# A change to a kernel

A Trainium2 kernel in raw Bass. Each change is traced through the code before it is run; then its result is given, and at the end why.

## The inputs

From the reference program:

~~~python
D_MODEL = 1024
BATCH = 1
SEQ = 256
DEPTH = 2
ATTN_WIDTH = D_MODEL // 2
HEAD_DIM = 64
N_ATTN_HEADS = ATTN_WIDTH // HEAD_DIM
DILATED_PATTERNS = ((128, 1), (512, 4), (2048, 16))
REL_BUCKETS = 32
REL_MAX_DISTANCE = 1024
SSM_WIDTH = D_MODEL - ATTN_WIDTH
SSM_GROUP = 16
SSM_GROUPS = SSM_WIDTH // SSM_GROUP
SSM_STATE = 64
STEP_MIN = 1e-3
STEP_MAX = 1e-1
PEER_HEADS = 8
PEER_KEYS = 128
PEER_EXPERTS = PEER_KEYS * PEER_KEYS
PEER_QUERY_DIM = 128
PEER_TOPK = 16
PEER_CHUNK = 128
EPS = 1e-6
NEG_INF = -1e30
kernel_name = "hybrid_dilated_attn_s5_peer_encoder"
_drawn_inputs = setup_inputs
def setup_inputs(seed: int = 0) -> dict:
    key = jax.random.key(seed)
    ks = jax.random.split(key, 24)
    f32 = jnp.float32
    def nrm(k, shape, scale):
        return jax.random.normal(k, shape, f32) * scale
    mix_in = 3 * ATTN_WIDTH + SSM_WIDTH
    ssm_shape = (DEPTH, 2, SSM_GROUPS, SSM_STATE)
    return {
        "x": nrm(ks[0], (BATCH, SEQ, D_MODEL), 1.0),
        "w_in": nrm(ks[1], (DEPTH, D_MODEL, mix_in), D_MODEL ** -0.5),
        "w_out": nrm(ks[2], (DEPTH, D_MODEL, D_MODEL), D_MODEL ** -0.5),
        "rel_bias": nrm(ks[3], (REL_BUCKETS, N_ATTN_HEADS), 0.5),
        "g_attn": 1.0 + nrm(ks[4], (DEPTH, ATTN_WIDTH), 0.05),
        "g_ssm": 1.0 + nrm(ks[5], (DEPTH, SSM_WIDTH), 0.05),
        "norm_mix": 1.0 + nrm(ks[6], (DEPTH, D_MODEL), 0.05),
        "norm_ffn": 1.0 + nrm(ks[7], (DEPTH, D_MODEL), 0.05),
        "lam_re": -0.5 + nrm(ks[8], ssm_shape, 0.01),
        "lam_im": math.pi * jnp.arange(SSM_STATE, dtype=f32) + nrm(ks[9], ssm_shape, 0.01),
        "log_step": jax.random.uniform(ks[10], (DEPTH, 2, SSM_GROUPS), f32,
                                       minval=math.log(STEP_MIN), maxval=math.log(STEP_MAX)),
        "b_re": nrm(ks[11], (DEPTH, 2, SSM_GROUPS, SSM_STATE, SSM_GROUP), (2 * SSM_GROUP) ** -0.5),
        "b_im": nrm(ks[12], (DEPTH, 2, SSM_GROUPS, SSM_STATE, SSM_GROUP), (2 * SSM_GROUP) ** -0.5),
        "c_re": nrm(ks[13], (DEPTH, 2, SSM_GROUPS, SSM_GROUP, SSM_STATE), (2 * SSM_STATE) ** -0.5),
        "c_im": nrm(ks[14], (DEPTH, 2, SSM_GROUPS, SSM_GROUP, SSM_STATE), (2 * SSM_STATE) ** -0.5),
        "d_skip": nrm(ks[15], (DEPTH, SSM_WIDTH), 1.0),
        "w_glu": nrm(ks[16], (DEPTH, SSM_WIDTH, 2 * SSM_WIDTH), SSM_WIDTH ** -0.5),
        "w_query": nrm(ks[17], (DEPTH, D_MODEL, PEER_HEADS * PEER_QUERY_DIM), D_MODEL ** -0.5),
        "sub_keys": nrm(ks[18], (DEPTH, 2, PEER_HEADS, PEER_KEYS, PEER_QUERY_DIM // 2),
                         (PEER_QUERY_DIM // 2) ** -0.5),
        "expert_u": nrm(ks[19], (DEPTH, PEER_EXPERTS, D_MODEL), D_MODEL ** -0.5),
        "expert_v": nrm(ks[20], (DEPTH, PEER_EXPERTS, D_MODEL), PEER_HEADS ** -0.5),
        "norm_final": 1.0 + nrm(ks[21], (D_MODEL,), 0.05),
    }
def setup_inputs(seed=0):
    import zlib
    import numpy as np
    out = dict(_drawn_inputs(seed))
    spreads = {}
    factors = {}
    for name, (base, spread) in spreads.items():
        noise = np.random.default_rng([zlib.crc32(name.encode()), seed]).standard_normal(out[name].shape)
        drawn = base * np.exp(spread * noise) if base else spread * noise
        out[name] = __import__('jax').numpy.asarray(drawn.astype(out[name].dtype))
    for name, factor in factors.items():
        out[name] = (out[name] * factor).astype(out[name].dtype)
    return out
~~~

## The kernel

This version passes the check below. Parts that the changes do not touch are left out, as marked.

~~~python
import concourse.bass as bass
from concourse import mybir
from contextlib import ExitStack
F32 = mybir.dt.float32
F32R = mybir.dt.float32r
U32 = mybir.dt.uint32
ALU = mybir.AluOpType
ACT = mybir.ActivationFunctionType
AX = mybir.AxisListType
P = 128
D = 1024
S = 256
DEPTH = 2
AW = 512
HD = 64
NH = 8
NQ = 4
DC = D // P
TT = S // P
NT = 8
# ... lines 21 to 25 left out
ROUND = 12582912.0
# ... lines 27 to 34 left out
TOEP = 2 * S
# ... lines 36 to 39 left out
SLOTS = 6
# ... lines 41 to 59 left out
def encoder(nc, x, w_in, w_out, w_glu, w_query, keys, expert_u, expert_v, rel_bias, gains,
            norm_final, ssm_par, ssm_b, ssm_c, consts, bucket_rows, out):
    ctx = ExitStack()
    with ctx:
        def sb(name, shape, dt=F32):
            return ctx.enter_context(nc.sbuf_tensor(name, shape, dt))
        def sem(name):
            return ctx.enter_context(nc.semaphore(name))
        cst = sb("cst", [P, NCONST])
        ident, antiident, iota = cst[:, 0:P], cst[:, P:2 * P], cst[:, 2 * P:3 * P]
        steps_ab = cst[:, 3 * P:3 * P + 32]
        iota16 = cst[:, 2 * P:2 * P + TOPK]
        gain = sb("gain", [P, 28])
        g_mix, g_ffn, g_cat, d_skip = gain[:, 0:8], gain[:, 8:16], gain[:, 16:24], gain[:, 24:28]
        tiny = sb("tiny", [P, 5])
        eps_c, half_pi_c, one_c, quarter_c, half_c = (tiny[:, i:i + 1] for i in range(5))
# ... lines 76 to 99 left out
        arena = sb("arena", [P, PK * S])
        gates = arena[:, :].rearrange("p (c t) -> p c t", t=S)
        at = [0]
        def take(words):
            at[0] += words
            assert at[0] <= PK * S
            return arena[:, at[0] - words:at[0]]
        xs_f = take(TT * D)
        xs = xs_f.rearrange("p (a n) -> p a n", a=TT)
        angle = take(NQ * NT * 32).rearrange("p (n j) -> p n j", j=32)
        par = take(3 * 32).rearrange("p (k n) -> p k n", k=3)
        sm = take(24 * 32).rearrange("p (k n) -> p k n", k=24)
        PAR_READ = -(-at[0] // S)
        c_low_f = take(3 * 2 * NT * 32)
        c_half = [f.rearrange("p (j n m) -> p j n m", j=3, n=2 * NT) for f in (c_low_f, side[:, :])]
        bias_at = at[0]
        bias_f = take(NH * 3 * P)
        bias = bias_f.rearrange("p (h n) -> p h n", h=NH)
# ... lines 118 to 121 left out
        raw_at = at[0]
# ... lines 123 to 126 left out
        attn_f = take(TT * AW)
        attn = attn_f.rearrange("p (a n) -> p a n", a=TT)
        C_RAW = NQ * NT * 2 * 32
        C_TMP = 2 * 2 * NT * 32
# ... lines 131 to 134 left out
        turn_f = take(SLOTS * 2 * S)
        state = turn_f.rearrange("p (s r t) -> p s r t", s=SLOTS, r=2)
        turn2 = take(2 * 2 * S).rearrange("p (s r t) -> p s r t", s=2, r=2)
# ... lines 138 to 144 left out
        w_out_sb = arena[:, big:big + DC * D].rearrange("p (k n) -> p k n", k=DC)
        xn = arena[:, big + DC * D:big + DC * D + TT * D].rearrange("p (a n) -> p a n", a=TT)
        GFIN_READ = -(-(at[0] + D) // S)
# ... lines 148 to 158 stand in the diff
        hT_f = take(DC * S)
        hT = hT_f.rearrange("p (k t) -> p k t", k=DC)
        mixn = hT_f.rearrange("p (a n) -> p a n", a=TT)
        wq_slot = [f.rearrange("p (k n) -> p k n", k=DC) for f in (attn_f, slots)]
        key_slot = v_sb
        at[0] = big
        assert big + DC * D + TT * D >= EARLY * S
# ... lines 166 to 185 left out
        assert at[0] <= stat_end - 32
        xb = xs
        gfin = b_f[:, 0:D]
        rows_sb = sel_T[0:33, 0:2, :].rearrange("p k t -> p (k t)")
# ... lines 190 to 205 stand in the diff
            return sum(n % NT not in DVE_TILES for n in range(m))
        ps = ctx.enter_context(nc.psum_tensor("ps", [P, 8, 512], F32))
        toep_d = nc.dram_tensor("toep_scratch", [NH, TOEP], F32, kind="Internal")
        x_d = nc.dram_tensor("x_scratch", [P, TT * D], F32, kind="Internal")
        s_const = sem("s_const")
        s_memset = sem("s_memset")
        s_xin = sem("s_xin")
        s_rel = sem("s_rel")
        s_relones = sem("s_relones")
        s_toep_mm = sem("s_toep_mm")
        s_toep_sb = sem("s_toep_sb")
        s_toep_d = sem("s_toep_d")
        s_gain = sem("s_gain")
        s_par = sem("s_par")
        s_bias = sem("s_bias")
        s_layer = sem("s_layer")
        s_xsum = sem("s_xsum")
        s_rms = sem("s_rms")
        s_rstd = sem("s_rstd")
        s_xn = sem("s_xn")
        s_tr = sem("s_tr")
        s_hT = sem("s_hT")
# ... lines 228 to 230 left out
        s_coef = sem("s_coef")
        s_w_free = sem("s_w_free")
        s_w_u = sem("s_w_u")
        s_w_qk = sem("s_w_qk")
# ... lines 235 to 240 stand in the diff
        s_v_sb = sem("s_v_sb")
        s_turns = sem("s_turns")
        s_turn_read = sem("s_turn_read")
        s_tab = sem("s_tab")
        s_c = sem("s_c")
# ... lines 246 to 314 left out
        def over(ap, n):
            return ap.unsqueeze(1).broadcast_to([ap.shape[0], n, ap.shape[1]])
        @block.sync
        def _(sp):
            sp.dma_start(par, ssm_par[0:1, :, :, :].rearrange("o p k n -> (o p) k n")).then_inc(s_par, 16)
# ... lines 320 to 325 stand in the diff
            overlap = bass.AP(toep_d, 0, [[1, P], [TOEP, NH], [1, 3 * P]])
            def load_u(l, c, s):
# ... lines 328 to 336 left out
            def load_c(l, at_raw):
                sp.dma_start(arena[:, at_raw:at_raw + C_RAW].rearrange("p (q w) -> p q w", q=NQ),
                             ssm_c[bass.ds(l * NQ, NQ), :, :].rearrange("q p w -> p q w")).then_inc(s_c_ld, 16)
            def load_b(it, half):
                sp.wait_ge(s_bu, NT * it + 4 + 4 * half)
                n = NT * P
                sp.dma_start(b_f[:, half * n:(half + 1) * n],
                             ssm_b[bass.ds(it, 1), :, half * n:(half + 1) * n].rearrange("o p n -> (o p) n"))\
                    .then_inc(s_b_ld[half], 16)
            def first_load(l, part):
                if part == 0:
                    load_w(l * NQ, 3, 1, s_w_u)
                elif part == 1:
                    load_w(l * NQ, 0, 2, s_w_qk)
                elif part == 2:
                    load_w(l * NQ, 2, 1, s_w_v)
# ... lines 353 to 360 stand in the diff
            def layer(l, more):
                sp.wait_ge(s_layer, 1 + l)
                with sp.Fori(0, NQ - 1) as q:
# ... lines 364 to 430 left out
                sp.dma_start(h_raw, hT).then_inc(s_hraw, 16)
# ... lines 432 to 468 left out
                load_c(l + 1 if more else l, raw_at)
                with sp.Fori(0, (WIDE - WIDE_AHEAD - 2) // 2 - 1) as i:
                    late_loads(i + 1)
                for c in range(PK - WIDE_AHEAD, PK):
                    next_v(c, c % 2)
                if not more:
# ... lines 475 to 483 stand in the diff
            for a in range(TT):
                sp.wait_ge(s_fin, a + 1)
                sp.dma_start(out[a * P:(a + 1) * P, :], xn[:, a, :]).then_inc(s_out, 16)
# ... lines 487 to 495 stand in the diff
                for c in range(DC):
                    m = pe.transpose(ps[:, 2 * a + c // 4, (c % 4) * P:(c % 4 + 1) * P],
                                     src[:, a, c * P:(c + 1) * P], ident)
                    if c % 4 == 3:
                        m.then_inc(sem_done, 1)
# ... lines 501 to 509 stand in the diff
                def project(q, kind, lo, hi):
                    it = l * NQ + q
# ... lines 512 to 532 left out
                def b_pair(q, p):
                    it, half = l * NQ + q, p // 2
                    if p % 2 == 0:
                        pe.wait_ge(s_b_ld[half], 16 * (it + 1))
# ... lines 537 to 546 left out
                def c_product(q, n, j, src):
                    k, o = n % 4, n // 4 * S
                    kind, part = ((0, 0), (2, 1), (1, 1), (2, 0))[j]
                    return pe.matmul(ps[32 * k:32 * k + 32, 7, o:o + S], c_of(q, kind, n), src[:, part, :],
                                     start=(j == 0), stop=(j == 3))
                def c_pair(q, p):
                    it = l * NQ + q
                    if p == 0:
                        pe.wait_ge(s_ysum, 1 + it)
                        pe.wait_ge(s_c, 2 * l + q // 2 + 1)
# ... lines 557 to 613 left out
                def attention(q, s, late):
                    if (s, late) == (0, True):
                        if q == 0:
                            pe.wait_ge(s_bias, 16 * (l + 1))
# ... lines 618 to 631 left out
                pe.wait_ge(s_hT, (2 * l + 1) * 4)
# ... lines 633 to 707 left out
                def first_query(a):
                    pe.wait_ge(s_hT, (2 * l + 1) * 4 + 2 * a + 2)
# ... lines 710 to 842 left out
                with pe.Fori(0, (WIDE - WIDE_AHEAD) // 4) as i:
                    for j in range(4):
                        c = i * 4 + j + WIDE_AT
                        down(c, j % 2)
                        pe.wait_ge(s_pre_late, l * WIDE + i * 4 + j + 1)
# ... lines 848 to 853 stand in the diff
            AHEAD_HALF = (0, 1, 0, 1, 0, 1, 0, 1)
            def fenced(func=ACT.Copy):
                act.activation(fence[0:1, 0:1], fence[0:1, 1:2], func)
            def table_of(func):
                act.drain()
                act.activation(fence[0:1, 0:1], fence[0:1, 1:2], func)
            def step_sizes(l):
                act.wait_ge(s_par, 16 * (l + 1))
                act.activation(sm[:, 0, :], par[:, 2, :], ACT.Exp).then_inc(s_p1, 1)
            def step_powers(l):
                act.wait_ge(s_p2, l + 1)
                act.activation(sm[:, 3, :], sm[:, 2, :], ACT.Exp)
                act.activation(sm[:, 9, :], sm[:, 7, :], ACT.Sin, scale=TWO_PI_BELOW)
                act.activation(sm[:, 8, :], sm[:, 7, :], ACT.Abs)
                act.drain()
                act.activation(sm[:, 10, :], sm[:, 8, :], ACT.Sin, scale=-TWO_PI_BELOW, bias=half_pi_c)\
# ... lines 870 to 891 stand in the diff
                    both = tab[:, :, tiles, :].rearrange("p s n t -> p s (n t)")
# ... lines 893 to 898 left out
                    act.activation(both[:, 0, :], ps[:, TURN_BANK, :], ACT.Abs, bias=quarter_c).then_inc(s_turn_read, 1)
# ... lines 900 to 902 left out
                    act.activation(both, both, ACT.Sin, scale=-TWO_PI_BELOW, bias=half_pi_c).then_inc(s_tab, 1)
# ... lines 904 to 910 left out
                def copy_qk(q):
                    act.wait_ge(s_proj, 3 + 3 * (l * NQ + q) + 2)
                    act.activation(qT, ps[:, 1, 0:S], ACT.Copy, scale=HD ** -0.5)
                    act.activation(kT, ps[:, 1, S:2 * S], ACT.Copy).then_inc(s_qk_sb, 1)
# ... lines 915 to 919 left out
                def exps(q, head):
                    act.wait_ge(s_max, (l * NQ + q) * 2 + head + 1)
                    for a in range(TT):
                        s = 2 * head + a
                        m = act.activation(probs[:, s, :], ps[:, SCORE_BANK[head], a * S:(a + 1) * S], ACT.Exp,
                                           bias=stat[:, 8 + s:9 + s], accum_out=stat[:, 12 + s:13 + s])
# ... lines 926 to 930 left out
                def gelu_y(q):
# ... lines 932 to 934 left out
                    act.activation(yT[:, q, :], ysum[:, 1, :], ACT.Gelu).then_inc(s_yT, 1)
                angles(0)
                copy_u(0)
                angles(1)
# ... lines 939 to 945 stand in the diff
                    if more:
# ... lines 947 to 966 left out
                act.activation(stat[:, 20:22], stat[:, 16:18], ACT.Sqrt, bias=eps_c, scale=1.0 / AW)\
                    .then_inc(s_rms, 1)
# ... lines 969 to 978 left out
                act.activation(stat[:, 22:24], stat[:, 18:20], ACT.Sqrt, bias=eps_c, scale=1.0 / AW)\
                    .then_inc(s_rms, 1)
                def high_u(c, s, nth):
                    act.wait_ge(s_u_ld[s], 16 * (l * U_LD[s] + WIDE_LD[s] + nth + 1))
                    act.wait_ge(s_u_mm, 2 + l * PK + c - 1)
                    act.activation(u_hl[s][:, 0, :, :], u_raw[s][:, :, :], ACT.Copy).then_inc(s_u_hi, 1)
                def high_early(c, k, nth, free=True):
# ... lines 986 to 991 left out
                    act.activation(early_hl[k][:, 0, :, :], early_raw[k].rearrange("p (k n) -> p k n", k=DC),
                                   ACT.Copy).then_inc(s_u_hi, 1)
# ... lines 994 to 997 left out
                for a in range(TT):
# ... lines 999 to 1001 left out
                    act.activation(stat[:, 2 + a:3 + a], stat[:, a:a + 1], ACT.Sqrt, bias=eps_c,
                                   scale=1.0 / D).then_inc(s_rms, 1)
                    act.wait_ge(s_hT, (2 * l + 1) * 4 + 2 * a + 2)
                    act.activation(h_hl[:, 0, :, a * P:(a + 1) * P], hT[:, :, a * P:(a + 1) * P], ACT.Copy)\
                        .then_inc(s_hhi, 1)
                def high_v(c, s, raw, signal, nth):
                    act.wait_ge(signal, 16 * nth)
                    act.wait_ge(s_v_mm, 2 + l * PK + c - 1)
                    act.activation(v_hl[s][:, 0, :], raw, ACT.Copy).then_inc(s_v_hi, 1)
# ... lines 1011 to 1023 left out
                def copy_q(h, bank=6):
                    act.wait_ge(s_q, l * PH + h + 1)
                    act.activation(qh, ps[:, bank, 0:S], ACT.Copy).then_inc(s_qh, 1)
# ... lines 1027 to 1055 left out
                act.activation(sel_T[:, 2, :], ps[:, 3, 0:S], ACT.Copy).then_inc(s_selT, 1)
# ... lines 1057 to 1076 left out
                for t in range(N_BATCH):
# ... lines 1078 to 1084 left out
                    act.activation(gates[:, EARLY:PK, t * HOT:(t + 1) * HOT],
                                   ps[:, t % GATE_BANKS, :].rearrange("p (t c) -> p c t", c=PK)[:, EARLY:PK, :],
                                   ACT.Copy).then_inc(s_gates, 1)
# ... lines 1088 to 1115 left out
                with act.Fori(0, (WIDE - WIDE_AHEAD) // 4) as i:
# ... lines 1117 to 1120 left out
                for j in range(WIDE_AHEAD):
                    n = WIDE - WIDE_AHEAD + j
# ... lines 1123 to 1137 stand in the diff
            dve.memset(fence[:, :], 0.0)
            dve.memset(eps_c, EPS)
# ... lines 1140 to 1150 left out
            dve.sem_inc(s_xsum, TT)
# ... lines 1152 to 1157 left out
            def tt(o, a, b, op):
                return dve.tensor_tensor(o, a, b, op)
# ... lines 1160 to 1168 stand in the diff
                tt(sig, lr, step, ALU.mult)
                dve.drain()
                dve.tensor_scalar(turns, theta, INV_TWO_PI, None, ALU.mult)
                dve.drain()
                dve.tensor_scalar(whole, turns, ROUND, ROUND, ALU.add, ALU.subtract)
                dve.drain()
                dve.scalar_tensor_tensor(theta, whole, -TWO_PI_A, theta, ALU.mult, ALU.add)
                dve.drain()
                dve.scalar_tensor_tensor(theta, whole, -TWO_PI_B, theta, ALU.mult, ALU.add)
                dve.drain()
                dve.tensor_scalar(sm[:, 6, :], theta, INV_TWO_PI, None, ALU.mult)
                dve.drain()
# ... lines 1181 to 1243 stand in the diff
                    dve.drain()
                    dve.tensor_scalar(xn[:, a, :], xs[:, a, :], stat[:, 4 + a:5 + a], None, ALU.mult)\
                        .then_inc(s_xn, 1)
                def gained(dst, a, g, transposed, count, done):
                    for j in range(2):
                        dve.wait_ge(transposed, count + 2 * a + j + 1)
# ... lines 1250 to 1260 stand in the diff
                    shape = [P, 2, 16, 16]
                    a_part = some[:, :, 0:16].unsqueeze(3).broadcast_to(shape)
                    if g < FIRST_PAIRS:
                        b_some = some[:, :, 16:32]
                    else:
                        o = n_all + (g - FIRST_PAIRS) * 32
# ... lines 1267 to 1275 left out
                def turn_in(q, n):
# ... lines 1277 to 1285 left out
                    if n in DVE_TILES:
# ... lines 1287 to 1289 left out
                        tt(z[:, 1, :], z[:, 1, :], bu[:, 0, :], ALU.subtract).then_inc(s_pp, 1)
                    else:
# ... lines 1292 to 1294 left out
                        tt(turn2[:, s, :, :], bu, two(0, n), ALU.mult).then_inc(s_pp, 1)
                def scan(q, n):
# ... lines 1297 to 1303 left out
                    for r in range(2):
                        dve.tensor_tensor_scan(z[:, r, :], r_all, z[:, r, :], 0.0,
                                               ALU.mult, ALU.add).then_inc(s_state, 1)
# ... lines 1307 to 1320 left out
                def y_sum(q):
                    it = l * NQ + q
                    dve.wait_ge(s_y, SLOTS + (it + 1) * NT)
                    dve.scalar_tensor_tensor(ysum[:, 0, :], u_all[:, q, 0, :], d_skip[:, q:q + 1], ps[:, 7, 0:S],
                                             ALU.mult, ALU.add)
                    dve.drain()
                    dve.wait_ge(s_yT, 1 + it)
                    tt(ysum[:, 1, :], ysum[:, 0, :], ps[:, 7, S:2 * S][:, ::-1], ALU.add).then_inc(s_ysum, 1)
# ... lines 1329 to 1346 stand in the diff
                        y_sum(q - 1)
                    scan(q, 2 * s)
# ... lines 1349 to 1358 left out
                dve.wait_ge(s_rms, 6 * l + 3)
# ... lines 1360 to 1365 left out
                def mixed(a, j, bank):
                    dve.wait_ge(s_mixtr, 4 * l + 2 * j + a + 1)
                    tt(mixT[:, 4 * j:4 * j + 4, a * P:(a + 1) * P], ps[:, bank, :].rearrange("p (c t) -> p c t", c=4),
                       g_cat[:, 4 * j:4 * j + 4].unsqueeze(2).broadcast_to([P, 4, P]), ALU.mult).then_inc(s_mixT, 1)
# ... lines 1370 to 1372 left out
                def add_x(a, half):
                    dve.wait_ge(s_wo, 4 * l + 2 * a + half + 1)
# ... lines 1375 to 1387 left out
                dve.wait_ge(s_rms, 6 * l + 4)
# ... lines 1389 to 1500 left out
                def weights_early(c, s):
# ... lines 1502 to 1505 left out
                    tt(w_hl[s][:, 1, :], g, w_hl[s][:, 0, :].bitcast(F32), ALU.subtract).then_inc(s_wt, 1)
# ... lines 1507 to 1528 left out
                def pre_wide(n, s, bank):
                    dve.wait_ge(s_wt, l * PK + WIDE_AT + n - 1)
                    dve.wait_ge(s_u_mm, 2 + l * PK + WIDE_AT + n + 1)
                    dve.tensor_reduce(act_w[:, s, :], ps[:, bank, :].rearrange("p (r t) -> p t r", r=2), AX.X, ALU.add)                        .then_inc(s_pre_late, 1)
                for j in range(AHEAD):
# ... lines 1534 to 1536 left out
                        low_u(WIDE_AT + j // 2, j // 2 % 2)
                    if j >= AHEAD - 2:
# ... lines 1539 to 1545 stand in the diff
                    weights(c, j % 2)
                    low_v(c, j % 2, v_raw[j % 2])
                    low_u(c + WIDE_AHEAD, j % 2)
                    pre_wide(i * 4 + j + 2, j % 2, WIDE_BANK[(j + 2) % 4])
                with dve.Fori(0, ANGLES_AT) as i:
# ... lines 1551 to 1562 left out
                dve.wait_ge(s_c, 2 * (l + 2))
                for a in range(TT):
# ... lines 1565 to 1568 left out
                    for half in range(2):
                        o = xs[:, a, half * 512:(half + 1) * 512]
                        m = tt(o, o, ps[:, 2 * a + half, :], ALU.add)
                        if half and a + 1 < TT:
                            m.then_inc(s_xsum, 1)
                m.then_inc(s_xsum, 1)
                dve.wait_ge(s_xsum, (l + 2) * TT)
                dve.memset(fence[:, 2:3], 0.0).then_inc(s_layer, 1)
            dve.wait_ge(s_gfin, 16)
            for a in range(TT):
                dve.wait_ge(s_rms, 6 * DEPTH + a + 1)
                dve.reciprocal(stat[:, 4 + a:5 + a], stat[:, 2 + a:3 + a])
                dve.drain()
                dve.scalar_tensor_tensor(xn[:, a, :], xs[:, a, :], stat[:, 4 + a:5 + a], gfin,
                                         ALU.mult, ALU.mult).then_inc(s_fin, 1)
        @block.gpsimd
        def _(pool):
            def tt(o, a, b, op):
                return pool.tensor_tensor(o, a, b, op)
            def low_early(l, c, k):
# ... lines 1589 to 1618 stand in the diff
                    tt(z[:, 0, :], z[:, 0, :], turn2[:, s, 1, :], ALU.add)
                    tt(z[:, 1, :], z[:, 1, :], turn2[:, s, 0, :], ALU.subtract).then_inc(s_drive, 1)
                def turn_out(q, n):
# ... lines 1622 to 1624 left out
                    tt(outc[n % 4], state[:, (q * NT + n) % SLOTS, :, :], over(tab[:, 1, n, :], 2), ALU.mult)\
# ... lines 1626 to 1632 left out
                pool.wait_ge(s_toep_d, 16)
                for g in range(NQ * PAIRS):
                    q, s = divmod(g, PAIRS)
                    if g + 1 < NQ * PAIRS:
                        for n in range((g + 1) % PAIRS * 2, (g + 1) % PAIRS * 2 + 2):
                            if n not in DVE_TILES:
# ... lines 1639 to 1644 stand in the diff
                for j in range(FREE_AHEAD):
                    low_early(l, EARLY + j, j)
                pool.wait_ge(s_selT, l + 1)
                for t in range(N_BATCH):
                    pool.wait_ge(s_hot1, l * N_BATCH + t + 1)
                    tt(hot1[t % BATCHES], hot1[t % BATCHES], sel_T[:, 2, t * HOT:(t + 1) * HOT].unsqueeze(2)
# ... lines 1651 to 1657 stand in the diff
    import concourse.bacc as bacc
    from concourse.bass_utils import run_bass_kernel_spmd
    f32 = np.float32
    L = DEPTH
    def lay(a, shape, perm, to):
        return np.ascontiguousarray(np.asarray(a).reshape(shape).transpose(perm).reshape(to))
# ... lines 1664 to 1671 left out
    a_v = lay(expert_v, (L, PK, PK, D), (0, 1, 2, 3), (L * PK, PK, D))
    a_gain = np.ascontiguousarray(np.concatenate(
        [columns(norm_mix, 8), columns(norm_ffn, 8), columns(g_attn, 4), columns(g_ssm, 4),
         columns(d_skip, 4)], axis=2))
    def per_state(a):
        return np.asarray(a).reshape(L, 2, NQ, 4, 2, 64).transpose(0, 4, 5, 2, 1, 3).reshape(L, P, 32)
# ... lines 1678 to 1691 stand in the diff
    a_const[:, 0:P] = np.eye(P)
    a_const[:, P:2 * P] = np.eye(P)[::-1]
    a_const[:, 2 * P:3 * P] = np.arange(P)
    a_const[:, 3 * P:3 * P + 16] = 16 * np.arange(16)
    a_const[:, 3 * P + 16:] = np.arange(16)
    delta = np.arange(TOEP) - (S - 1)
# ... lines 1698 to 1719 left out
~~~

## The check

Each version is built for the chip and then run in the instruction-level simulator with its race detector on. The run must end, and the outputs must be finite and agree with the reference within bounds. A version can fail by a data race, a semaphore race, a deadlock, NaN or inf, wrong values, a read of memory that it has not written, or a refusal by the build. The simulator fills memory that was never written with NaN and refuses most reads of bytes that still belong to an earlier tile. The race detector takes semaphore waits and drains, with what follows from them, as order. Queue order serves between TensorE's matmuls and transposes, except in the row-tile case below; on another engine it does not order a compute instruction's write after an earlier compute instruction's read, whatever the distance. It also counts as data races, when nothing orders them, two engines on one PSUM bank and 32-partition quadrant, reads included; two matmuls from different row tiles of one tiling mode into one bank and quadrant; and two Pool instructions in which different Q7 cores both read or both write the same 16 partitions, the cores being counted from each operand's start partition. A wait on an engine's compute instruction covers its earlier compute instructions. Most reads of SBUF or PSUM bytes last written under another tensor's name are refused, padding included.

## Change 1, to the kernel above

~~~diff
--- before.py
+++ after.py
@@ -148,11 +148,12 @@
         b_f = take(NT * 2 * P)
         b_sb = b_f.rearrange("p (n r m) -> p n r m", n=NT, r=2)
         mixT = b_f.rearrange("p (k t) -> p k t", k=DC)
-        first_c = at[0]
         probs_f = take(4 * S)
+        c_raw_first = probs_f.rearrange("p (q r n m) -> p q r n m", q=2, r=2, n=NT)
         probs = probs_f.rearrange("p (s t) -> p s t", s=4)
         pT = take(2 * S).rearrange("p (s a t) -> p s a t", s=2, a=TT)
-        yT = take(4 * S).rearrange("p (k t) -> p k t", k=4)
+        yT_f = take(4 * S)
+        yT = yT_f.rearrange("p (k t) -> p k t", k=4)
         ysum = take(2 * S).rearrange("p (s t) -> p s t", s=2)
         stat = take(32)
         stat_end = at[0]
@@ -190,16 +191,16 @@
         rel_sb = sel_T[0:33, 2, 0:NH]
         toep_sb = act_w[0:NH, :, :].rearrange("p k t -> p (k t)")
         def c_raw_at(o):
-            return arena[:, o:o + C_RAW].rearrange("p (n r m) -> p n r m", n=NQ * NT, r=2)
+            return arena[:, o:o + C_RAW].rearrange("p (q r n m) -> p q r n m", q=NQ, r=2, n=NT)
         def c_tmp_at(o):
-            return arena[:, o:o + C_TMP].rearrange("p (j n m) -> p j n m", j=2, n=2 * NT)
+            return arena[:, o:o + C_TMP]
         def c_of(q, kind, n):
             return c_half[q // 2][:, kind, q % 2 * NT + n, :]
         SCORE_BANK = (2, 4)
         MAG_BANK = 3
         WIDE_BANK = (6, 7, 4, 5)
         TURN_BANK = 0
-        FIRST_PAIRS = 3
+        FIRST_PAIRS = 4
         DVE_TILES = (1, 3, 5)
         POOL_TILES = NQ * (NT - len(DVE_TILES))
         def pool_drives(m):
@@ -235,6 +236,7 @@
         s_w_v = sem("s_w_v")
         s_b_ld = [sem(f"s_b_ld{i}") for i in range(2)]
         s_c_ld = sem("s_c_ld")
+        s_c_late = sem("s_c_late")
         s_proj = sem("s_proj")
         s_u_sb = sem("s_u_sb")
         s_qk_sb = sem("s_qk_sb")
@@ -320,6 +322,7 @@
             sp.dma_start(cst[:, :], consts).then_inc(s_const, 16)
             for a in range(TT):
                 sp.dma_start(xs[:, a, :], x[a * P:(a + 1) * P, :]).then_inc(s_xin, 16)
+            sp.dma_start(gain[:, :], gains[0:1, :, :].rearrange("o p n -> (o p) n")).then_inc(s_gain, 16)
             sp.wait_ge(s_relones, 1)
             sp.dma_start(rel_sb[0:32, :], rel_bias).then_inc(s_rel, 16)
             sp.dma_start(rows_sb, bucket_rows).then_inc(s_rel, 16)
@@ -353,8 +356,10 @@
                 else:
                     sp.dma_start(gain[:, :], gains[bass.ds(l, 1), :, :].rearrange("o p n -> (o p) n"))\
                         .then_inc(s_gain, 16)
-                    sp.wait_ge(s_toep_d, 16)
-                    sp.dma_start(bias, overlap).then_inc(s_bias, 16)
+                    load_bias()
+            def load_bias():
+                sp.wait_ge(s_toep_d, 16)
+                sp.dma_start(bias, overlap).then_inc(s_bias, 16)
             def load_par(l):
                 sp.dma_start(par, ssm_par[bass.ds(l, 1), :, :, :].rearrange("o p k n -> (o p) k n"))\
                     .then_inc(s_par, 16)
@@ -475,9 +480,16 @@
                     sp.wait_ge(s_wt, l * PK + GFIN_READ)
                     sp.dma_start(gfin, norm_final.partition_broadcast(P)).then_inc(s_gfin, 16)
             first_load(0, 0)
-            load_c(0, first_c)
-            for part in range(1, 4):
-                first_load(0, part)
+            sp.dma_start(c_raw_first.rearrange("p q r n m -> p q (r n m)"),
+                         ssm_c[0:2, :, :].rearrange("q p w -> p q w")).then_inc(s_c_ld, 16)
+            first_load(0, 1)
+            first_load(0, 2)
+            sp.wait_ge(s_toep_mm, 1)
+            for q in range(2, NQ):
+                sp.dma_start(c_half[1][:, 0:2, (q - 2) * NT:(q - 1) * NT, :].rearrange("p r n m -> p r (n m)"),
+                             ssm_c[q:q + 1, :, :].rearrange("o p w -> (o p) w").rearrange("p (r w) -> p r w", r=2))\
+                    .then_inc(s_c_late, 16)
+            load_bias()
             with sp.Fori(0, DEPTH - 1) as l:
                 layer(l, True)
             layer(DEPTH - 1, False)
@@ -487,9 +499,6 @@
             sp.wait_ge(s_out, 16 * TT)
         @block.tensor
         def _(pe):
-            pe.wait_ge(s_const, 16)
-            pe.wait_ge(s_rel, 32)
-            pe.matmul(ps[0:NH, 0, :], rel_sb, rows_sb, start=True, stop=True).then_inc(s_toep_mm, 1)
             AHEAD_BANK = (6, 6, 7, 7, 4, 4, 5, 5)
             AHEAD_HALF = (0, 1, 0, 1, 0, 1, 0, 1)
             def transposes(src, a, sem_done):
@@ -501,9 +510,11 @@
             def keep_busy(n, bank):
                 for _ in range(n):
                     pe.matmul(ps[:, bank, 0:S], ident, cst[:, 0:S], start=True, stop=True)
+            pe.wait_ge(s_const, 16)
+            keep_busy(8, 7)
+            pe.wait_ge(s_rel, 32)
+            pe.matmul(ps[0:NH, 4, :], rel_sb, rows_sb, start=True, stop=True).then_inc(s_toep_mm, 1)
             with pe.Fori(0, DEPTH) as l:
-                pe.wait_ge(s_toep_sb, 1)
-                keep_busy(10, 7)
                 for a in range(TT):
                     pe.wait_ge(s_xn, 4 * l + a + 1)
                     transposes(xn, a, s_tr)
@@ -848,6 +859,7 @@
                         up_wide(c + WIDE_AHEAD, early_hl[j % 2], AHEAD_BANK[2 * j])
                 for c in range(PK - WIDE_AHEAD, PK):
                     down(c, c % 2, last=(c == PK - 1))
+                keep_busy(10, 7)
         @block.scalar
         def _(act):
             AHEAD_BANK = (6, 6, 7, 7, 4, 4, 5, 5)
@@ -870,22 +882,25 @@
                     .then_inc(s_p3, 1)
             act.wait_ge(s_memset, 1)
             step_sizes(0)
+            def squares(src, n, j, scratch):
+                return act.activation(scratch[:, 0:n], src, ACT.Square, accum_out=stat[:, j:j + 1])
+            def row_norm(a):
+                squares(xs[:, a, :], D, a, turn_f)
+                act.drain()
+                act.activation(stat[:, 2 + a:3 + a], stat[:, a:a + 1], ACT.Sqrt, bias=eps_c,
+                               scale=1.0 / D).then_inc(s_rms, 1)
+            table_of(ACT.Sqrt)
+            for a in range(TT):
+                act.drain()
+                act.wait_ge(s_xin, 16 * (a + 1))
+                row_norm(a)
+            act.drain()
             step_powers(0)
             act.wait_ge(s_toep_mm, 1)
-            act.activation(toep_sb, ps[0:NH, 0, :], ACT.Copy).then_inc(s_toep_sb, 1)
+            act.activation(toep_sb, ps[0:NH, 4, :], ACT.Copy).then_inc(s_toep_sb, 1)
             act.wait_ge(s_toep_sb, 1)
             act.dma_start(toep_d.ap(), toep_sb).then_inc(s_toep_d, 16)
-            def squares(src, n, j, scratch):
-                return act.activation(scratch[:, 0:n], src, ACT.Square, accum_out=stat[:, j:j + 1])
             with act.Fori(0, DEPTH) as l:
-                table_of(ACT.Sqrt)
-                for a in range(TT):
-                    act.wait_ge(s_xsum, l * TT + a + 1)
-                    act.wait_ge(s_xin, 16 * (a + 1))
-                    squares(xs[:, a, :], D, a, turn_f)
-                    act.drain()
-                    act.activation(stat[:, 2 + a:3 + a], stat[:, a:a + 1], ACT.Sqrt, bias=eps_c,
-                                   scale=1.0 / D).then_inc(s_rms, 1)
                 table_of(ACT.Sin)
                 def angles(g):
                     tiles = slice(g % PAIRS * 2, g % PAIRS * 2 + 2)
@@ -939,7 +954,7 @@
                 angles(2)
                 copy_qk(0)
                 copy_v(0)
-                act.wait_ge(s_c, 2 * (l + 1))
+                act.wait_ge(s_c, 2 * l + 1)
                 for q in range(NQ):
                     more = q + 1 < NQ
                     angles(q * PAIRS + 3)
@@ -1123,15 +1138,11 @@
                     late_v(WIDE_AT + n, j % 2, AHEAD // 2 + n // 2)
                     if j < 2:
                         gelu_wide(n + 2, j % 2)
-            table_of(ACT.Sqrt)
-            for a in range(TT):
-                act.wait_ge(s_xsum, DEPTH * TT + a + 1)
-                if a:
+                table_of(ACT.Sqrt)
+                for a in range(TT):
                     act.drain()
-                squares(xs[:, a, :], D, a, turn_f)
-                act.drain()
-                act.activation(stat[:, 2 + a:3 + a], stat[:, a:a + 1], ACT.Sqrt, bias=eps_c,
-                               scale=1.0 / D).then_inc(s_rms, 1)
+                    act.wait_ge(s_xsum, (l + 1) * TT + a + 1)
+                    row_norm(a)
         @block.vector
         def _(dve):
             dve.memset(rel_sb, 1.0).then_inc(s_relones, 1)
@@ -1160,9 +1171,6 @@
             lr, li, step = par[:, 0, :], par[:, 1, :], sm[:, 0, :]
             theta, sig, mag, turns, whole, phi = (sm[:, i, :] for i in (1, 2, 3, 4, 5, 7))
             n_all = NQ * NT
-            def wide(i):
-                return sm[:, i, :].unsqueeze(2).broadcast_to([P, n_all, 32])
-            ab = over(steps_ab, n_all)
             def step_angles(l):
                 dve.wait_ge(s_p1, l + 1)
                 tt(theta, li, step, ALU.mult)
@@ -1181,63 +1189,67 @@
                 dve.tensor_scalar(sm[:, 6, :], sm[:, 6, :], 0.5, -0.5, ALU.min, ALU.max)
                 dve.drain()
                 dve.tensor_copy(phi, sm[:, 6, :]).then_inc(s_p2, 1)
-            part_turns = turn2[:, :, :, :].rearrange("p s r t -> p (s r t)").rearrange("p (n j) -> p n j", j=32)
-            def fine_angles(part):
+            turns_f = turn2[:, :, :, :].rearrange("p s r t -> p (s r t)").rearrange("p (n j) -> p n j", j=32)
+            every, first, others = slice(0, n_all), slice(0, NT), slice(NT, n_all)
+            def fine_angles(part, tiles=every):
+                n = tiles.stop - tiles.start
+                some, part_turns, ab = angle[:, tiles, :], turns_f[:, tiles, :], over(steps_ab, n)
+                def wide(i):
+                    return sm[:, i, tiles].unsqueeze(2).broadcast_to([P, n, 32])
                 dve.drain()
                 if part == 0:
                     dve.tensor_scalar(sm[:, 11, :], sm[:, 6, :], GRID14, GRID14, ALU.add, ALU.subtract)
                     dve.drain()
                     tt(sm[:, 12, :], sm[:, 6, :], sm[:, 11, :], ALU.subtract)
                 if part == 1:
-                    tt(angle, wide(11), ab, ALU.mult)
+                    tt(some, wide(11), ab, ALU.mult)
                 if part in (2, 6):
-                    dve.tensor_scalar(part_turns, angle, ROUND, ROUND, ALU.add, ALU.subtract)
+                    dve.tensor_scalar(part_turns, some, ROUND, ROUND, ALU.add, ALU.subtract)
                 if part in (3, 7):
-                    tt(angle, angle, part_turns, ALU.subtract)
+                    tt(some, some, part_turns, ALU.subtract)
                 if part == 4:
                     tt(part_turns, wide(12), ab, ALU.mult)
                 if part == 5:
-                    tt(angle, angle, part_turns, ALU.add)
+                    tt(some, some, part_turns, ALU.add)
             sin, cos = sm[:, 9, :], sm[:, 10, :]
-            re, im, den, tmp = (sm[:, i, :] for i in (13, 14, 15, 16))
-            f_re, f_im, nf_re, nf_im = (sm[:, i, :] for i in (17, 18, 19, 20))
+            re, im, den, tmp, re_by, im_by = (sm[:, i, :] for i in (13, 14, 15, 16, 21, 22))
+            f_re, f_im, nf_re, nf_im, cross = (sm[:, i, :] for i in (17, 18, 19, 20, 23))
+            def divisors(l):
+                dve.wait_ge(s_par, 16 * (l + 1))
+                tt(den, lr, lr, ALU.mult)
+                tt(tmp, li, li, ALU.mult)
+                dve.drain()
+                tt(den, den, tmp, ALU.add)
+                dve.drain()
+                dve.reciprocal(den, den)
+                dve.drain()
+                tt(re_by, lr, den, ALU.mult)
+                tt(im_by, li, den, ALU.mult)
             def coefficients(l, part):
+                dve.drain()
                 if part == 0:
-                    dve.drain()
                     dve.wait_ge(s_p3, l + 1)
                     tt(re, mag, cos, ALU.mult)
                     tt(im, mag, sin, ALU.mult)
-                    tt(den, lr, lr, ALU.mult)
-                    tt(tmp, li, li, ALU.mult)
                     dve.drain()
                     dve.tensor_scalar(re, re, -1.0, None, ALU.add)
-                    tt(den, den, tmp, ALU.add)
                 if part == 1:
-                    dve.drain()
-                    dve.reciprocal(den, den)
-                    tt(f_re, re, lr, ALU.mult)
-                    tt(tmp, im, li, ALU.mult)
+                    tt(f_re, re, re_by, ALU.mult)
+                    tt(tmp, im, im_by, ALU.mult)
+                    tt(cross, im, re_by, ALU.mult)
+                    tt(den, re, im_by, ALU.mult)
                     dve.drain()
                     tt(f_re, f_re, tmp, ALU.add)
-                    tt(f_im, im, lr, ALU.mult)
-                    dve.drain()
-                    tt(tmp, re, li, ALU.mult)
-                if part == 2:
-                    dve.drain()
-                    tt(f_im, f_im, tmp, ALU.subtract)
-                    tt(f_re, f_re, den, ALU.mult)
-                    dve.drain()
-                    tt(f_im, f_im, den, ALU.mult)
-                    dve.tensor_scalar(nf_re, f_re, -1.0, None, ALU.mult)
-                    dve.drain()
-                    dve.tensor_scalar(nf_im, f_im, -1.0, None, ALU.mult).then_inc(s_coef, 1)
+                    tt(f_im, cross, den, ALU.subtract)
+                    tt(nf_im, den, cross, ALU.subtract)
+                    dve.drain()
+                    dve.tensor_scalar(nf_re, f_re, -1.0, None, ALU.mult).then_inc(s_coef, 1)
+            divisors(0)
             dve.wait_ge(s_const, 16)
             step_angles(0)
-            for part in range(8):
-                fine_angles(part)
-            for part in range(3):
-                coefficients(0, part)
-            with dve.Fori(0, DEPTH) as l:
+            fine_angles(0)
+            fine_angles(1, first)
+            for l in range(DEPTH):
                 def normed(a, count):
                     dve.wait_ge(s_rms, count)
                     dve.reciprocal(stat[:, 4 + a:5 + a], stat[:, 2 + a:3 + a])
@@ -1250,11 +1262,19 @@
                         tt(dst[:, 4 * j:4 * j + 4, a * P:(a + 1) * P],
                            ps[:, 2 * a + j, :].rearrange("p (c t) -> p c t", c=4),
                            g[:, 4 * j:4 * j + 4].unsqueeze(2).broadcast_to([P, 4, P]), ALU.mult).then_inc(done, 1)
-                for a in range(TT):
-                    normed(a, 6 * l + a + 1)
+                def first_angles(parts, tiles):
+                    if l == 0:
+                        for part in parts:
+                            fine_angles(part, tiles)
+                normed(0, 6 * l + 1)
+                first_angles((2,), first)
+                normed(1, 6 * l + 2)
+                first_angles((3, 4), first)
                 dve.wait_ge(s_gain, 16 * (l + 1))
-                for a in range(TT):
-                    gained(hT, a, g_mix, s_tr, 8 * l, s_hT)
+                gained(hT, 0, g_mix, s_tr, 8 * l, s_hT)
+                first_angles((5,), first)
+                gained(hT, 1, g_mix, s_tr, 8 * l, s_hT)
+                first_angles((6, 7), first)
                 def block_turns(g):
                     q, p = divmod(g, PAIRS)
                     some = angle[:, q * NT + 2 * p:q * NT + 2 * p + 2, :]
@@ -1329,18 +1349,26 @@
                 dve.wait_ge(s_tr, 8 * l + 4)
                 dve.memset(fence[:, 2:3], 0.0)
                 block_turns(0)
+                if l == 0:
+                    coefficients(0, 0)
+                    coefficients(0, 1)
                 block_turns(1)
                 dve.wait_ge(s_p3, l + 1)
                 dve.tensor_copy(ps[:, MAG_BANK, 0:n_all], mag)
+                first_angles((1,), others)
                 turn_in(0, 0)
                 turn_in(0, 1)
                 block_turns(2)
+                first_angles((2, 3), others)
                 for g in range(NQ * PAIRS):
                     q, s = divmod(g, PAIRS)
                     if g + 1 < NQ * PAIRS:
                         for j in range(2):
                             turn_in((g + 1) // PAIRS, (g + 1) % PAIRS * 2 + j)
                     if g == 0:
+                        first_angles((4, 5, 6, 7), others)
+                    if g == 1:
+                        dve.drain()
                         dve.tensor_copy(ps[:, MAG_BANK, n_all:n_all + (NQ * NT - 2 * FIRST_PAIRS) * 16]
                                         .rearrange("p (n b) -> p n b", b=16), angle[:, 2 * FIRST_PAIRS:, 16:32])
                     if q and s == 1:
@@ -1539,7 +1567,9 @@
                         pre_wide(j - AHEAD + 2, j % 2, WIDE_BANK[j - AHEAD + 2])
                     if j == 1:
                         step_angles(l + 1)
-                    if j in (5, 6, 7):
+                    if j == 3:
+                        divisors(l + 1)
+                    if j in (5, 6):
                         coefficients(l + 1, j - 5)
                 def late_block(i, j):
                     c = i * 4 + j + WIDE_AT
@@ -1589,30 +1619,40 @@
                 pool.wait_ge(s_u_hi, l * SPLIT + c + 1)
                 tt(early_hl[k][:, 1, :, :], early_raw[k].rearrange("p (k n) -> p k n", k=DC),
                    early_hl[k][:, 0, :, :].bitcast(F32), ALU.subtract).then_inc(s_u_lo, 1)
-            def c_terms(l, raw, tmp):
+            def c_ready(l):
                 pool.wait_ge(s_coef, l + 1)
                 pool.wait_ge(s_c_ld, 16 * (l + 1))
                 tt(fence[:, 3:4], fence[:, 4:5], fence[:, 4:5], ALU.add)
-                for half in range(2):
-                    tiles = slice(half * 2 * NT, (half + 1) * 2 * NT)
-                    def f(i):
-                        return sm[:, i, tiles].unsqueeze(2).broadcast_to([P, 2 * NT, 32])
-                    cre, cim, c = raw[:, tiles, 0, :], raw[:, tiles, 1, :], c_half[half]
-                    pool.drain()
-                    tt(tmp[:, 0, :, :], cre, f(17), ALU.mult)
-                    tt(tmp[:, 1, :, :], cim, f(18), ALU.mult)
-                    pool.drain()
-                    tt(c[:, 0, :, :], tmp[:, 0, :, :], tmp[:, 1, :, :], ALU.subtract)
-                    tt(c[:, 1, :, :], tmp[:, 1, :, :], tmp[:, 0, :, :], ALU.subtract)
-                    pool.drain()
-                    tt(tmp[:, 0, :, :], cre, f(20), ALU.mult)
-                    tt(tmp[:, 1, :, :], cim, f(19), ALU.mult)
-                    pool.drain()
-                    tt(c[:, 2, :, :], tmp[:, 0, :, :], tmp[:, 1, :, :], ALU.add).then_inc(s_c, 1)
+            def c_terms(q, nq, part, cre, cim, words):
+                n = nq * NT
+                tmp = words[:, 0:2 * n * 32].rearrange("p (j q n m) -> p j q n m", j=2, q=nq, n=NT)
+                c = c_half[q // 2][:, :, q % 2 * NT:q % 2 * NT + n, :].rearrange("p j (q n) m -> p j q n m", q=nq)
+                def f(i):
+                    return sm[:, i, q * NT:q * NT + n].rearrange("p (q n) -> p q n", q=nq).unsqueeze(3)\
+                        .broadcast_to([P, nq, NT, 32])
+                pool.drain()
+                if part == 0:
+                    tt(tmp[:, 0, :, :, :], cre, f(20), ALU.mult)
+                    tt(tmp[:, 1, :, :, :], cim, f(19), ALU.mult)
+                if part == 1:
+                    tt(c[:, 2, :, :, :], tmp[:, 0, :, :, :], tmp[:, 1, :, :, :], ALU.add)
+                if part == 2:
+                    tt(tmp[:, 0, :, :, :], cre, f(17), ALU.mult)
+                    tt(tmp[:, 1, :, :, :], cim, f(18), ALU.mult)
+                if part == 3:
+                    tt(c[:, 0, :, :, :], tmp[:, 0, :, :, :], tmp[:, 1, :, :, :], ALU.subtract)
+                    m = tt(c[:, 1, :, :, :], tmp[:, 1, :, :, :], tmp[:, 0, :, :, :], ALU.subtract)
+                    if q + nq in (2, NQ):
+                        m.then_inc(s_c, 1)
+            def c_terms_late(q, part):
+                raw = c_half[1][:, :, (q - 2) * NT:(q - 1) * NT, :].rearrange("p j (q n) m -> p j q n m", q=1)
+                c_terms(q, 1, part, raw[:, 0, :, :, :], raw[:, 1, :, :, :], yT_f[:, 2 * S:4 * S])
             pool.wait_ge(s_memset, 1)
             pool.wait_ge(s_toep_mm, 1)
-            c_terms(0, c_raw_at(first_c), c_tmp_at(first_c + C_RAW))
-            with pool.Fori(0, DEPTH) as l:
+            c_ready(0)
+            for part in range(4):
+                c_terms(0, 2, part, c_raw_first[:, :, 0, :, :], c_raw_first[:, :, 1, :, :], yT_f)
+            for l in range(DEPTH):
                 def drives(q, n):
                     s, it, z = n % 2, l * NQ + q, state[:, (q * NT + n) % SLOTS, :, :]
                     pool.wait_ge(s_pp, 2 + it * NT + n + 1)
@@ -1639,6 +1679,10 @@
                                 drives((g + 1) // PAIRS, n)
                     for j in range(2):
                         turn_out(q, 2 * s + j)
+                    if l == 0 and g == 0:
+                        pool.wait_ge(s_c_late, 32)
+                    if l == 0 and g < 8:
+                        c_terms_late(2 + g // 4, g % 4)
                 with pool.Fori(0, EARLY_LD) as i:
                     for k in range(4):
                         low_early(l, i * 4 + k, k)
@@ -1651,7 +1695,11 @@
                        .broadcast_to([P, HOT, PK]), ALU.mult).then_inc(s_gated, 1)
                 pool.drain()
                 pool.wait_ge(s_wt, l * PK + TMP_READ)
-                c_terms(l + 1, c_raw_at(raw_at), c_tmp_at(raw_at + 4 * S + TT * P + TT * AW))
+                c_ready(l + 1)
+                raw, words = c_raw_at(raw_at), c_tmp_at(raw_at + 4 * S + TT * P + TT * AW)
+                for q in range(0, NQ, 2):
+                    for part in range(4):
+                        c_terms(q, 2, part, raw[:, q:q + 2, 0, :, :], raw[:, q:q + 2, 1, :, :], words)
 def kernel(x, w_in, w_out, rel_bias, g_attn, g_ssm, norm_mix, norm_ffn, lam_re, lam_im, log_step,
            b_re, b_im, c_re, c_im, d_skip, w_glu, w_query, sub_keys, expert_u, expert_v, norm_final):
     import numpy as np
@@ -1678,14 +1726,14 @@
     steps = np.broadcast_to(np.asarray(log_step)[..., None], (L, 2, 32, 64))
     a_par = np.ascontiguousarray(np.stack([per_state(lam_re), per_state(lam_im), per_state(steps)], axis=2))
     a_b = np.zeros((L, NQ, 4, 2, 16, 2, 4, 2, 2, 64), f32)
-    a_c = np.zeros((L, NQ, 2, 64, 2, 4, 2, 2, 16), f32)
+    a_c = np.zeros((L, NQ, 2, 64, 2, 2, 4, 2, 16), f32)
     for r, (b, c) in enumerate(((b_re, c_re), (b_im, c_im))):
         b = np.asarray(b).reshape(L, 2, NQ, 4, 2, 64, 16)
         c = np.asarray(c).reshape(L, 2, NQ, 4, 2, 16, 64)
         for k in range(4):
             for g in range(2):
                 a_b[:, :, k, g, :, :, k, r, g, :] = b[:, :, :, k, g].transpose(0, 2, 4, 1, 3)
-                a_c[:, :, g, :, :, k, r, g, :] = c[:, :, :, k, g].transpose(0, 2, 4, 1, 3)
+                a_c[:, :, g, :, r, :, k, g, :] = c[:, :, :, k, g].transpose(0, 2, 4, 1, 3)
     a_b = a_b.reshape(L * NQ, P, NT * 2 * P)
     a_c = a_c.reshape(L * NQ, P, NT * 2 * 32)
     a_const = np.zeros((P, NCONST), f32)
~~~

### Trace

**Step 1. Hunks in order.**
- Arena names: `first_c` goes. `c_raw_first` views `probs_f` as (q2, r2, n8, m32), and `yT_f` is named.
- `c_raw_at` becomes (q r n m), `c_tmp_at` goes flat, `FIRST_PAIRS` goes from 3 to 4.
- New semaphore `s_c_late`.
- SP: `gain` loads early. Layer 0's C arrives as q 0-1 into `probs_f` and q 2-3 into `c_half[1]`; `load_bias()` is last.
- PE: the Toeplitz product moves from bank 0 to bank 4, the `s_toep_sb` wait goes, and `keep_busy` on bank 7 moves.
- ACT: `row_norm` runs before the loop and at each layer's end. The `s_c` wait becomes `2 * l + 1`.
- DVE: `fine_angles(part, tiles)` is split; `divisors` is split off `coefficients`, which has two parts; the layer loop is unrolled; `first_angles` is spread through layer 0.
- Pool: `c_terms` is cut into parts, the late ones run in place at g < 8, and the layer loop is unrolled.
- Host: `a_c` is reordered to r, dir, k, g, m.

**Step 2. C layout and space.** `probs_f` has 4·256 = 1024 words and two q need 2·512 = 1024. A late load is `[P, 2, 256]` on both sides. In `a_c[:, :, g, :, r, :, k, g, :]` the free axes are L, NQ, 64, dir, 16, which is what `transpose(0, 2, 4, 1, 3)` delivers. `tmp` for two q is 2·16·32 = 1024 words, all of `yT_f`; for one q it is 512, the slice `2 * S:4 * S`. The shapes agree.

**Step 3. In-place late terms.** Do `c[:, 0]` and `c[:, 1]` overwrite raw values too soon? Raw sits in kinds 0 and 1. Part 1 writes kind 2 only, part 2 reads the raw values last, and part 3 begins with `pool.drain()` before it writes kinds 0 and 1. The load itself is covered by `pool.wait_ge(s_c_late, 32)`, the full count of its two DMAs. The order holds.

**Step 4. Count of `s_c`.** Layer 0: q + nq = 2 gives 1; q = 2 alone gives 3, no increment; q = 3 gives 4, total 2. The terms for layer 1 make 3 and 4, and the last ones 5 and 6. PE waits `2 * l + q // 2 + 1`: 1, 1, 2, 2, then 3, 3, 4, 4. DVE waits `2 * (l + 2)`: 4, then 6. ACT's lowered wait of 1 lets `exps` write `probs` after part 3 of q 0-1, and the reads of raw ended in part 2. `yT` rows 2 and 3 are written after y of q = 2, which needs `s_c` at 2. The counts fit.

**Step 5. `s_rms`.** Two before the loop, then two mixing norms, two FFN norms and two closing norms per layer: 6l + 1, 6l + 2, 6l + 3 and so on, and 14 in all. The final wait is `6 * DEPTH + a + 1` = 13, 14. `squares` into `turn_f` is separated by `act.drain()` on each turn, and DVE's first state write follows `normed(1, 2)`. Nothing is lost here.

**Step 6. Coefficients.** `f_im = cross - den` is im·lr/d − re·li/d, and `nf_im` is its negative. Every read of a fresh value follows a drain. `s_coef` is raised on the last instruction, and a wait on it covers the earlier ones. `sm` has 24 rows and the highest used is 23. Could the start stall? Pool now waits for `s_coef` inside DVE's layer 0; `coefficients(0, 0)` needs only `s_p3`, which ACT raises before its loop. No cycle is seen.

**Step 7. PE banks.** Bank 4 is read by ACT after `s_toep_mm`. Scores in bank 4 need `s_qk_sb`, raised later in ACT's stream. Which bank the u and v projections use is in left-out lines. `keep_busy(10, 7)` at a layer's end follows the last `down`, the place it had before from the second layer on.

**Step 8. Scratch of the split angle reduction.** `turns_f` is all of `turn2` flattened: 2·2·256 = 1024 words as 32 tiles of 32. `part_turns` is `turns_f[:, tiles, :]`, so for `others` = 8..32 it covers words 256 to 1023. In `turn2`'s own indices, s = 0, r = 1 is words 256 to 511, and s = 1 is 512 to 1023.

Previously all eight parts ran before the layer loop, when no rotation used `turn2`. Now the DVE order in layer 0 is:
- `first_angles((1,), others)`, writing `angle` only;
- `turn_in(0, 0)`, `turn_in(0, 1)`, `block_turns(2)`;
- `first_angles((2, 3), others)`, whose part 2 writes `part_turns`;
- g = 0: `turn_in(0, 2)`, `turn_in(0, 3)`, then `first_angles((4, 5, 6, 7), others)`, whose parts 4 and 6 write `part_turns`.

**Step 9. Who else holds those words?** Tile 0 is not in `DVE_TILES = (1, 3, 5)`, so `turn_in(0, 0)` ends with `tt(turn2[:, s, :, :], bu, two(0, n), ALU.mult).then_inc(s_pp, 1)`. Pool's `drives` takes `s` = `n % 2` = 0, waits `s_pp` and does `tt(z[:, 0, :], z[:, 0, :], turn2[:, s, 1, :], ALU.add)`. That operand is words 256 to 511, inside part 2's output.

Is DVE held until Pool has read? `fine_angles` opens with `dve.drain()`, which settles DVE only. The overview page of the Trainium skill says engines run in parallel and synchronise through semaphores alone, so a Vector drain gives no order with Pool. A wait on `s_drive` would give that order. Some lines of `turn_in` and `block_turns` are left out, so for tile 0 an unseen wait in `turn_in(0, 1)` cannot be excluded by reading.

**Step 10. Tile 2 settles more.** At g = 0, `turn_in(0, 2)` fills `turn2[:, 0]` with tile 2's product. `turn_in(0, 3)` takes the DVE branch, and tile 3's slot has odd s, so it has no need of tile 2's drive. Part 4 then writes `tt(part_turns, wide(12), ab, ALU.mult)` into words 256 to 511, while `drives(0, 2)` reads `turn2[:, 0, 1, :]`. `scan(q, 2 * s)`, which consumes driven states, comes after this in the loop body.

Timing worsens it: Pool first waits `s_coef` and runs four long `c_terms` parts before any drive, so DVE can overwrite the product before Pool reads it. The state would then take angle scratch instead of the rotated input. In the other direction, parts 5 and 7 read only what DVE wrote after its own drains.

**Step 11. Remaining places.** The copy at g = 1 of `angle[:, 2 * FIRST_PAIRS:, 16:32]` follows part 7 and a drain. With `FIRST_PAIRS = 4`, groups 0 to 3 use tiles 0 to 7, finished by `first_angles((6, 7), first)`. The bank 3 copy has 32 + 24·16 = 416 words of 512. All sound.

**Step 12. Weighing.** The one fault found is `fine_angles` on `others` using `turn2` as scratch while Pool's `drives` still reads it, with no printed semaphore between DVE's write and Pool's read. Finite wrong values could follow, but the unordered access is what the detector meets first. The forecast is a data race in layer 0, at the second or fourth part of the angles for the later tiles.

Verdict before the run: it fails with a data race (chance of passing: 7 in 100).

### Result

The version failed with a semaphore race.

~~~text
SemaphoreRace: Activation (I-4100) waits for semaphore $102 s_xin >= 16, which can be met by SP (I-54) (incremented it to 16) and also by SP (I-55) (incremented it to 32): on hardware the wait may pass after either.
~~~

## Trying a fix

Activation (I-4100) is the first pass of `act.wait_ge(s_xin, 16 * (a + 1))` before the layer loop. SP (I-54) and SP (I-55) are the two loads of `xs`, each adding 16 to `s_xin` with no wait between them. DMAs are not ordered across engines, so increments of tile 1's load can help to reach 16 while part of tile 0 is missing. The old loop first waited for `s_xsum`, raised by `dve.sem_inc(s_xsum, TT)`. The change dropped that wait for layer 0. The repair must make the count unambiguous. Only the full 16 * TT does so on one semaphore; two semaphores could break left-out waits on `s_xin`. `s_c_late` is already awaited in full, at 32.

~~~diff
--- before.py
+++ after.py
@@ -893,5 +893,5 @@
             for a in range(TT):
                 act.drain()
-                act.wait_ge(s_xin, 16 * (a + 1))
+                act.wait_ge(s_xin, 16 * TT)
                 row_norm(a)
             act.drain()
~~~

At 32 both loads have landed, and no further printed increment of `s_xin` exists, so that race closes. The loads wait for nothing from ACT, so no deadlock is added. The weight lies on what the message may have hidden: steps 9 and 10 of the trace found DVE's angle scratch in `turn2` unordered against Pool's `drives`. Nothing here touches it, and a data race there is the likelier outcome. Chance of passing: 22 in 100.

The patched version failed with a data race.

~~~text
RaceCondition: Single-core race (core 0)
WRITE(arena) without proper synchronization with prior op READ(arena) which is Pool instruction #14, but this WRITE is only synchronized with Pool instructions through #4.
Prior Instruction I-9036 :  PL TensorTensor wait:S[s_pp]>=3 out=[dt.float32@arena_set+19040:[[32768, 128], [1, 256]]] in=[dt.float32@arena_set+19040:[[32768, 128], [1, 256]], dt.float32@arena_set+22368:[[32768, 128], [1, 256]]] op=AluOpType.add 
Current Instruction I-6318 : DVE TensorScalarPtr out=[dt.float32@arena_set+22368:[[32768, 128], [1, 768]]] in=[dt.float32@arena_set+2304:[[32768, 128], [1, 768]], 12582912, 12582912] op0=AluOpType.add reverse0=False op1=AluOpType.subtract reverse1=False apply_transpose=False is_tensor_scalar_addr=False is_scalar_tensor_tensor=False is_tensor_tensor_scan=False negate_second_output=False 
~~~

### A second try, on top of the first

The first fault is gone; another that it hid now shows, the one of steps 8 and 9. Prior Pool I-9036 is `drives` for tile 0, adding `turn2[:, s, 1, :]` at arena word 22368. DVE I-6318 is part 2 of `first_angles((2, 3), others)`: 768 words written from 22368, with no order after that Pool read. Its leading drain settles DVE alone. Parts 4 and 6 write the same words at g = 0 against tile 2's product. The scratch must be dead or awaited. A wait on `s_drive` needs its starting count, which is in left-out lines. Running parts 2 to 7 before `turn_in(0, 0)` ends the scratch use before any product exists. A drain must follow, as `turn_in(0, 0)` overwrites words that part 7 reads.

~~~diff
--- before.py
+++ after.py
@@ -1356,9 +1356,9 @@
                 dve.wait_ge(s_p3, l + 1)
                 dve.tensor_copy(ps[:, MAG_BANK, 0:n_all], mag)
-                first_angles((1,), others)
+                first_angles((1, 2, 3, 4, 5, 6, 7), others)
+                dve.drain()
                 turn_in(0, 0)
                 turn_in(0, 1)
                 block_turns(2)
-                first_angles((2, 3), others)
                 for g in range(NQ * PAIRS):
                     q, s = divmod(g, PAIRS)
@@ -1366,6 +1366,4 @@
                         for j in range(2):
                             turn_in((g + 1) // PAIRS, (g + 1) % PAIRS * 2 + j)
-                    if g == 0:
-                        first_angles((4, 5, 6, 7), others)
                     if g == 1:
                         dve.drain()
~~~

Pool's first drive waits for `s_pp` from `turn_in(0, 0)`, which now follows all scratch use and a drain, so both directions are ordered. The parts wait for no semaphore, keep their order, and finish before the copy at g = 1, so no count or deadlock is added. The later angles still come after the first two blocks. What stays open is a third fault, perhaps around Pool's late C terms or the early loads, whose neighbours are partly left out. Chance of passing: 72 in 100.

The patched version passed the check.

The run confirms that both faults are closed in the simulator; it was not run on a chip. Both are cured. Given up: `row_norm(0)` now waits for tile 1's load too, and parts 2 to 7 no longer interleave with the first rotations. The new `dve.drain()` stands outside the `l == 0` test, so layer 1 runs it as well; no run tested it alone. That left-out lines wait on `s_xin` was a guess in the first try. Its sentence that only the full `16 * TT` makes the count unambiguous on one semaphore was too strict: SP could also wait for the first load before it starts the second, which orders the uncounted increments after the counted ones.

## Why change 1 failed

A wait for DMA loads that the waiter does not yet know to have landed is sound only if the increments it does not count are ordered after it or after the counted ones; loads in flight together are neither. The rule is the check's, and the Trainium skill's DMA page agrees: their engine increments can mix to fill 16.

On a chip `row_norm(0)` could then square rows that have not landed, which is real harm. That page reports such stale reads on trn2.

Before the change the same wait stood behind `act.wait_ge(s_xsum, l * TT + a + 1)`; why it was accepted there is not shown.

The second rule is that each write to borrowed scratch must be ordered against every other engine's reads of the buffer: after the read, by a semaphore, or, as in the patch that passed, before the data for that read is written. Before the change all eight parts for layer 0 ran ahead of the layer loop, before any product lay in `turn2`.

The trace in hindsight. No step visited `s_xin`. Step 1's ACT line records `row_norm` before the loop but not the wait in front of it, and step 5 counted `s_rms` and the drains of `row_norm` without asking what admits the first read of `xs`. Step 3 had used the sound form: 32, the full count of two loads on `s_c_late`.

Steps 8 and 9 named the second fault, and the run after the first patch bore them out for tile 0 and part 2. Step 9's unseen wait in `turn_in(0, 1)` is thereby excluded. Step 10's case, tile 2 against part 4, was never reported alone; the patched version removes both. Step 12 erred in expecting this fault to be what the detector meets first: the wait on `s_xin` is in ACT's prologue, before any rotation.

To carry over. When a wait on a DMA semaphore is moved earlier or loses a wait in front of it, count every DMA that may be in flight on that semaphore; a wait below their full sum identifies none of them unless the uncounted ones are ordered after the counted ones or after the wait. When work that borrows scratch moves later, ask which other engine reads that buffer by then.
